# Up projection: the seven-product groups become generators run interleaved, the operand sums move to a scratch slot, and the working-tile counts are rebalanced

A Trainium2 kernel in Tile, reviewed for correctness before it was run.

## The reference

~~~python
import math
import jax, jax.numpy as jnp
from jax import lax
import numpy as np
D_MODEL = 1024
BATCH = 1
SEQ = 1024
DEPTH = 1
N_META = 16
D_MIX = D_MODEL
D_ATTN = D_MIX // 2
D_CONV = D_MIX - D_ATTN
ATTN_HEADS = 4
HEAD_DIM = D_ATTN // (2 * ATTN_HEADS)
V_HEAD_DIM = 2 * HEAD_DIM
ROPE_DIM = HEAD_DIM // 4
ROPE_THETA = 500000.0
CONV_WIDTH = 31
D_FF = 4 * D_MODEL
Q_BLOCK = 128
EPS = 1e-6
N_Q_COLS = ATTN_HEADS * 2 * HEAD_DIM
N_K_COLS = ATTN_HEADS * 2 * HEAD_DIM
N_V_COLS = ATTN_HEADS * V_HEAD_DIM
N_C_COLS = 2 * D_CONV
D_IN = N_Q_COLS + N_K_COLS + N_V_COLS + N_C_COLS
kernel_name = "hymba_diffattn_conformer_hybrid"
def rms_norm(x, g):
    xf = x.astype(jnp.float32)
    y = xf * lax.rsqrt(jnp.mean(xf * xf, axis=-1, keepdims=True) + EPS)
    return (y * g.astype(jnp.float32)).astype(x.dtype)
def layer_norm(x, g, b):
    xf = x.astype(jnp.float32)
    mu = jnp.mean(xf, axis=-1, keepdims=True)
    var = jnp.mean(jnp.square(xf - mu), axis=-1, keepdims=True)
    y = (xf - mu) * lax.rsqrt(var + EPS)
    return (y * g.astype(jnp.float32) + b.astype(jnp.float32)).astype(x.dtype)
def lambda_init(layer_idx):
    return 0.8 - 0.6 * math.exp(-0.3 * layer_idx)
def rope_tables(length):
    inv_freq = ROPE_THETA ** (-jnp.arange(0, ROPE_DIM, 2, dtype=jnp.float32) / ROPE_DIM)
    ang = jnp.arange(length, dtype=jnp.float32)[:, None] * inv_freq[None, :]
    return jnp.cos(ang), jnp.sin(ang)
def apply_partial_rope(t, cos, sin):
    c = cos[None, :, None, None, :].astype(t.dtype)
    s = sin[None, :, None, None, :].astype(t.dtype)
    half = ROPE_DIM // 2
    x1 = t[..., :half]
    x2 = t[..., half:ROPE_DIM]
    rot = jnp.concatenate([x1 * c - x2 * s, x2 * c + x1 * s], axis=-1)
    return jnp.concatenate([rot, t[..., ROPE_DIM:]], axis=-1)
def diff_attention(q, k, v, q_gain, k_gain, lam_q1, lam_k1, lam_q2, lam_k2, subln_gain, lam_init):
    B, L, _ = q.shape
    n_blocks = -(-L // Q_BLOCK)
    Lp = n_blocks * Q_BLOCK
    q = q.reshape(B, L, ATTN_HEADS, 2, HEAD_DIM)
    k = k.reshape(B, L, ATTN_HEADS, 2, HEAD_DIM)
    v = v.reshape(B, L, ATTN_HEADS, V_HEAD_DIM)
    q = rms_norm(q, q_gain)
    k = rms_norm(k, k_gain)
    pad = Lp - L
    q = jnp.pad(q, ((0, 0), (0, pad), (0, 0), (0, 0), (0, 0)))
    k = jnp.pad(k, ((0, 0), (0, pad), (0, 0), (0, 0), (0, 0)))
    v32 = jnp.pad(v, ((0, 0), (0, pad), (0, 0), (0, 0))).astype(jnp.float32)
    cos, sin = rope_tables(Lp)
    q = apply_partial_rope(q, cos, sin)
    k = apply_partial_rope(k, cos, sin)
    lam = (jnp.exp(jnp.sum(lam_q1.astype(jnp.float32) * lam_k1.astype(jnp.float32)))
           - jnp.exp(jnp.sum(lam_q2.astype(jnp.float32) * lam_k2.astype(jnp.float32)))
           + lam_init)
    scale = HEAD_DIM ** -0.5
    key_pos = jnp.arange(Lp)
    def block(i):
        start = i * Q_BLOCK
        qb = lax.dynamic_slice_in_dim(q, start, Q_BLOCK, axis=1)
        s = jnp.einsum('bqhcd,bkhcd->bhcqk', qb, k).astype(jnp.float32) * scale
        q_pos = start + jnp.arange(Q_BLOCK)
        mask = key_pos[None, :] <= q_pos[:, None]
        s = jnp.where(mask[None, None, None], s, -jnp.inf)
        p = jax.nn.softmax(s, axis=-1)
        a = p[:, :, 0] - lam * p[:, :, 1]
        return jnp.einsum('bhqk,bkhe->bqhe', a, v32)
    o = lax.map(block, jnp.arange(n_blocks))
    o = jnp.transpose(o, (1, 0, 2, 3, 4)).reshape(B, Lp, ATTN_HEADS, V_HEAD_DIM)[:, :L]
    o = o.astype(v.dtype)
    o = rms_norm(o, subln_gain) * (1.0 - lam_init)
    return o.reshape(B, L, ATTN_HEADS * V_HEAD_DIM)
def conformer_conv(u, conv_w, conv_b, ln_g, ln_b):
    a, g = jnp.split(u, 2, axis=-1)
    h = a * jax.nn.sigmoid(g)
    h = lax.conv_general_dilated(
        h, conv_w[:, None, :].astype(h.dtype), window_strides=(1,),
        padding=[(CONV_WIDTH - 1, 0)],
        dimension_numbers=('NWC', 'WIO', 'NWC'),
        feature_group_count=D_CONV) + conv_b.astype(h.dtype)
    h = layer_norm(h, ln_g, ln_b)
    return jax.nn.silu(h)
def setup_inputs(seed: int = 0) -> dict:
    key = jax.random.key(seed)
    ks = jax.random.split(key, 20)
    f = jnp.float32
    n = lambda k, shape, s: (jax.random.normal(k, shape, f) * s).astype(f)
    return {
        "x": n(ks[0], (BATCH, SEQ, D_MODEL), 1.0),
        "meta_tokens": n(ks[1], (N_META, D_MODEL), 1.0),
        "norm1_gain": 1.0 + n(ks[2], (DEPTH, D_MODEL), 0.02),
        "w_in": n(ks[3], (DEPTH, D_MODEL, D_IN), D_MODEL ** -0.5),
        "q_norm_gain": 1.0 + n(ks[4], (DEPTH, HEAD_DIM), 0.02),
        "k_norm_gain": 1.0 + n(ks[5], (DEPTH, HEAD_DIM), 0.02),
        "lambda_q1": n(ks[6], (DEPTH, HEAD_DIM), 0.1),
        "lambda_k1": n(ks[7], (DEPTH, HEAD_DIM), 0.1),
        "lambda_q2": n(ks[8], (DEPTH, HEAD_DIM), 0.1),
        "lambda_k2": n(ks[9], (DEPTH, HEAD_DIM), 0.1),
        "subln_gain": 1.0 + n(ks[10], (DEPTH, V_HEAD_DIM), 0.02),
        "conv_w": n(ks[11], (DEPTH, CONV_WIDTH, D_CONV), CONV_WIDTH ** -0.5),
        "conv_b": n(ks[12], (DEPTH, D_CONV), 0.02),
        "conv_ln_gain": 1.0 + n(ks[13], (DEPTH, D_CONV), 0.02),
        "conv_ln_bias": n(ks[14], (DEPTH, D_CONV), 0.02),
        "w_out": n(ks[15], (DEPTH, D_MIX, D_MODEL), D_MIX ** -0.5),
        "norm2_gain": 1.0 + n(ks[16], (DEPTH, D_MODEL), 0.02),
        "w_up": n(ks[17], (DEPTH, D_MODEL, D_FF), D_MODEL ** -0.5),
        "w_down": n(ks[18], (DEPTH, D_FF, D_MODEL), D_FF ** -0.5),
    }
def reference(x, meta_tokens, norm1_gain, w_in, q_norm_gain, k_norm_gain,
              lambda_q1, lambda_k1, lambda_q2, lambda_k2, subln_gain,
              conv_w, conv_b, conv_ln_gain, conv_ln_bias, w_out,
              norm2_gain, w_up, w_down):
    B = x.shape[0]
    meta = jnp.broadcast_to(meta_tokens[None].astype(x.dtype), (B, N_META, D_MODEL))
    h = jnp.concatenate([meta, x], axis=1)
    for l in range(DEPTH):
        hn = rms_norm(h, norm1_gain[l])
        proj = jnp.einsum('bld,de->ble', hn, w_in[l])
        q = proj[..., :N_Q_COLS]
        k = proj[..., N_Q_COLS:N_Q_COLS + N_K_COLS]
        v = proj[..., N_Q_COLS + N_K_COLS:N_Q_COLS + N_K_COLS + N_V_COLS]
        u = proj[..., N_Q_COLS + N_K_COLS + N_V_COLS:]
        attn_out = diff_attention(q, k, v, q_norm_gain[l], k_norm_gain[l],
                                  lambda_q1[l], lambda_k1[l], lambda_q2[l], lambda_k2[l],
                                  subln_gain[l], lambda_init(l))
        conv_out = conformer_conv(u, conv_w[l], conv_b[l],
                                  conv_ln_gain[l], conv_ln_bias[l])
        mixed = jnp.concatenate([attn_out, conv_out], axis=-1)
        h = h + jnp.einsum('ble,ed->bld', mixed, w_out[l])
        hn = rms_norm(h, norm2_gain[l])
        a = jax.nn.relu(jnp.einsum('bld,df->blf', hn, w_up[l]))
        h = h + jnp.einsum('blf,fd->bld', a * a, w_down[l])
    return h[:, N_META:]
_drawn_inputs = setup_inputs
def setup_inputs(seed=0):
    import zlib
    import numpy as np
    out = dict(_drawn_inputs(seed))
    spreads = {}
    factors = {'norm1_gain': 2.851,
     'q_norm_gain': 6.126,
     'k_norm_gain': 5.251,
     'lambda_q1': 4.294,
     'lambda_k2': 8.0,
     'subln_gain': 5.054,
     'conv_b': 4.123,
     'conv_ln_gain': 6.486,
     'conv_ln_bias': 7.658,
     'norm2_gain': 3.51}
    for name, (base, spread) in spreads.items():
        noise = np.random.default_rng([zlib.crc32(name.encode()), seed]).standard_normal(out[name].shape)
        drawn = base * np.exp(spread * noise) if base else spread * noise
        out[name] = __import__('jax').numpy.asarray(drawn.astype(out[name].dtype))
    for name, factor in factors.items():
        out[name] = (out[name] * factor).astype(out[name].dtype)
    return out
~~~

## The kernel before

This version passed the check below.

Parts that the change does not touch are left out, as marked.

~~~python
import math
from contextlib import ExitStack
import concourse.bass as bass
import concourse.tile as tile
from concourse import mybir
from concourse.masks import make_identity
from concourse._compat import with_exitstack
F32 = mybir.dt.float32
F32R = mybir.dt.float32r
BF16 = mybir.dt.bfloat16
AF = mybir.ActivationFunctionType
ALU = mybir.AluOpType
AX = mybir.AxisListType
P = 128
D = 1024
NT = 8
NMETA = 16
NPOS = NMETA + NT * P
NH = 4
HD = 64
TAPS = 31
NF = 4096
EPS = 1e-6
NSLOT = 8
MASKED = -1e30
LATER = -200000
LOOK = 2
UQB = 2
FIN = 3
VPOS = (3,4)
APOSN = (3, 6)
SPOS = (4,6)
VBANK = "ssxxxxxxs"
C0 = -1
W0 = 12
AOUT = (16, 18, 20, 22, 24, 26, 28, 30)
KLAG = 1
YD = (0,2)
LNA = (0,1,2,3,4,5,6,7)
LNS = (0,2)
BLAG = 1
PRI = -150
XPA = (2,)
QG = 3
QDI = 1
WR = 2
W1T = 5
UT = 12
WRB = 2
WSB = 3
WPB = 7
NE = 3
RVB = 4
@with_exitstack
def hybrid_layer_kernel(
    ctx: ExitStack,
    tc: tile.TileContext,
# ... lines 58 to 71 left out
):
    nc = tc.nc
    V, S, T, G = nc.vector, nc.scalar, nc.tensor, nc.gpsimd
    cp = ctx.enter_context(tc.tile_pool(name="cp", bufs=1))
    sp = ctx.enter_context(tc.tile_pool(name="sp", bufs=3))
    big_pool = tc.tile_pool(name="big", bufs=NSLOT, reuse_waits="tile")
    big = big_pool.__enter__()
    dr = ctx.enter_context(tc.tile_pool(name="dr", bufs=1, space=bass.MemoryType.DRAM))
    tr_pool = tc.tile_pool(name="trp", bufs=2, space=bass.MemoryType.PSUM, reuse_waits="tile")
    trp = tr_pool.__enter__()
    ps_a = tc.tile_pool(name="ps_a", bufs=6, space=bass.MemoryType.PSUM, reuse_waits="tile")
    pa = ps_a.__enter__()
    def slot(shape, dt, name):
        return big.tile(shape, dt, tag="slot", name=name)
    def tmp(shape, dt, name):
        return sp.tile(shape, dt, tag="tmp", name=name, bufs=4)
    def small(shape, name, bufs=2):
        return sp.tile(shape, F32, tag=name, name=name, bufs=bufs)
    def tr_bank(name):
        return trp.tile([P, 4, P], F32, tag="tr", name=name)
    RS = G
    warm = cp.tile([P, 1], F32, tag="warm", name="warm")
    G.memset(warm, 0.0)
    S.activation(warm, warm, AF.Exp)
    ident = cp.tile([P, P], F32, tag="ident", name="ident")
    make_identity(nc, ident)
    identb = cp.tile([P, P], BF16, tag="identb", name="identb")
    V.tensor_copy(identb, ident)
    maskb = cp.tile([P, P], BF16, tag="maskb", name="maskb")
# ... lines 101 to 103 left out
    mhalf = cp.tile([P, 8], F32, tag="mhalf", name="mhalf")
    G.memset(mhalf, -0.5)
    def rsqrt_of(dst, ss, eps):
        parts, n = ss.shape
        ms = small([P, 8], "ms", 4)[:parts, :n]
        RS.tensor_scalar(ms, ss, eps, None, ALU.add)
        G.tensor_tensor(out=dst, in0=ms, in1=mhalf[:parts, :n], op=ALU.pow)
    def split(hi, lo, src, eng=None):
        S.activation(hi, src, AF.Copy)
        (eng or V).tensor_tensor(out=lo, in0=src, in1=hi.bitcast(F32), op=ALU.subtract)
    def load_row(w, src, k, gain=None, eng=None):
        raw = sp.tile([P, 512], F32, tag="raw", name="raw", bufs=4)
        nc.sync.dma_start(raw, src[k * P:(k + 1) * P, :])
        if gain is None:
            split(w[:, 0, k, :], w[:, 1, k, :], raw, eng)
# ... lines 119 to 122 left out
    def load_half(src, name, gain=None, pool=None):
        w = (pool or wpool[0]).tile([P, 2, 4, 512], F32R, tag="slot", name=name)
# ... lines 125 to 131 left out
    wp_a = tc.tile_pool(name="wp_a", bufs=2, reuse_waits="tile")
    wpool[0] = wp_a.__enter__()
    yt_pool = tc.tile_pool(name="yt_pool", bufs=1, side="right", reuse_waits="tile")
    ytp = yt_pool.__enter__()
    cv_pool = tc.tile_pool(name="cv_pool", bufs=1, side="right", reuse_waits="tile")
    cvp = cv_pool.__enter__()
    xm = cp.tile([P, 8, 48], F32R, tag="xm", name="xm")
    G.memset(xm.bitcast(F32), 0.0)
    mraw = slot([NMETA, D], F32, "mraw")
    nc.sync.dma_start(mraw, meta)
    xs = [slot([P, 4, D], F32, f"xs{g}") for g in range(2)]
    for t in range(2):
        nc.sync.dma_start(xs[0][:, t, :], x[t * P:(t + 1) * P, :])
    gains = cp.tile([P, 2, 8], F32, tag="gains", name="gains")
    nc.sync.dma_start(gains, ngains)
    xT = []
    for c in range(4):
        xT.append(slot([P, 2, 8, 260], F32R, f"xT{c}"))
    def xcol(t):
        return 4 + P * (t % 2)
    def norm_tile(src, parts, dst, t=-1):
        ss = small([P, 1], "ss")
        junk = sp.tile([P, D], BF16, tag="tmp", name="junk", bufs=4)
        S.activation(junk[:parts, :], src, AF.Square, accum_out=ss[:parts])
        rs = small([P, 1], "rs")
        rsqrt_of(rs[:parts], ss[:parts], D * EPS)
        V.tensor_scalar(src, src, rs[:parts, 0:1], D ** 0.5, ALU.mult, ALU.mult)
        for hf in range(2):
            bank = pa.tile([P, 4, P], F32, tag="mm", name="xtr") if t in XPA else tr_bank("xtr")
            for q in range(4):
                k = hf * 4 + q
                T.transpose(bank[:, q, :parts], src[:, k * P:(k + 1) * P], ident[:parts, :parts])
            dst(hf, bank)
    def meta_dst(hf, bank):
        ks = slice(4 * hf, 4 * hf + 4)
        split(xm[:, ks, 0:NMETA], xm[:, ks, 32:32 + NMETA], bank[:, :, :NMETA])
    norm_tile(mraw, NMETA, meta_dst)
# ... lines 169 to 182 left out
    for t in range(2, 8):
        nc.sync.dma_start(xs[t // 4][:, t % 4, :], x[t * P:(t + 1) * P, :])
    for t in range(2, 8):
        x_tile(t)
    cvec = cp.tile([P, 4, 4], F32, tag="cvec", name="cvec")
    nc.sync.dma_start(cvec, cols)
    cw = cvp.tile([P, 4, TAPS], F32, tag="cw", name="cw")
    nc.sync.dma_start(cw, taps)
    V.tensor_scalar(cw, cw, 0.5, None, ALU.mult)
    lnh = cp.tile([P, 2, 4], F32, tag="lnh", name="lnh")
    V.tensor_scalar(lnh[:, 0, :], cvec[:, :, 1], 0.5, None, ALU.mult)
    V.tensor_scalar(lnh[:, 1, :], cvec[:, :, 2], 0.5, None, ALU.mult)
    gsub = cp.tile([P, 1], F32, tag="gsub", name="gsub")
    V.tensor_scalar(gsub, cvec[:, 0, 3:4], (1.0 - 0.2) * P ** 0.5, None, ALU.mult)
    gq = tmp([P, HD], F32, "gq")
    gk = tmp([P, HD], F32, "gk")
    nc.sync.dma_start(gq, q_gain.partition_broadcast(P))
    nc.sync.dma_start(gk, k_gain.partition_broadcast(P))
    rtab = tmp([P, 9, 2, 8], F32, "rtab")
    nc.sync.dma_start(rtab, rope)
    tab_pool = tc.tile_pool(name="tab_pool", bufs=1, side="right", reuse_waits="tile")
    tbp = tab_pool.__enter__()
    qtab = tbp.tile([P, 9, 2, 16], F32, tag="qtab", name="qtab")
    ktab = tbp.tile([P, 9, 2, 16], F32, tag="ktab", name="ktab")
# ... lines 207 to 213 left out
    gqk = cp.tile([P, HD], F32, tag="gqk", name="gqk")
    V.memset(gqk, 1.0)
    V.tensor_tensor(out=gqk[:, 16:], in0=gq[:, 16:], in1=gk[:, 16:], op=ALU.mult)
    V.tensor_scalar(gqk[:, 16:], gqk[:, 16:], HD ** 0.5, None, ALU.mult)
    lraw = tmp([P, 4, HD], F32, "lraw")
    nc.sync.dma_start(lraw, lams.partition_broadcast(P))
    lpr = tmp([P, 2, HD], F32, "lpr")
    V.tensor_tensor(out=lpr, in0=lraw[:, 0:2, :], in1=lraw[:, 2:4, :], op=ALU.mult)
    lsum = cp.tile([P, 2], F32, tag="lsum", name="lsum")
    V.tensor_reduce(lsum, lpr, axis=AX.X, op=ALU.add)
    lexp = cp.tile([P, 2], F32, tag="lexp", name="lexp")
    S.activation(lexp, lsum, AF.Exp)
    nlam = cp.tile([P, 1], F32, tag="nlam", name="nlam")
    V.tensor_tensor(out=nlam, in0=lexp[:, 1:2], in1=lexp[:, 0:1], op=ALU.subtract)
    V.tensor_scalar(nlam, nlam, -(0.8 - 0.6 * math.exp(-0.3 * 0)), None, ALU.add)
    NK = NPOS // 2
    KO = NMETA // 2
    csum = cvp.tile([P, 4, 15], F32, tag="csum", name="csum")
    V.tensor_tensor(out=csum, in0=cw[:, :, 30:1:-2], in1=cw[:, :, 29::-2], op=ALU.add)
    cb2 = cvp.tile([P, 4], F32, tag="cb2", name="cb2")
    V.tensor_scalar(cb2, cvec[:, :, 0], 2.0, None, ALU.mult)
    yt = ytp.tile([P, 4, NPOS], F32, tag="yt", name="yt")
    def fir(dst, src, k0, tap, n, bias, ka, kb):
# ... lines 237 to 240 left out
        for d in range(1, n):
            lo = max(ka, d)
            o = dst[:, lo - k0:kb - k0]
            V.scalar_tensor_tensor(o, src[:, lo - d:kb - d], tap(d), o, ALU.mult, ALU.add)
    cab = {}
    def conv_taps(j, ka, kb, which):
# ... lines 247 to 253 left out
        with tc.high_priority(offset=LATER):
            if ka == 0:
                cab[j] = [cvp.tile([P, NK - KO + o], F32, tag=n, name=n) for n, o in (("ca", 0), ("cb", 1), ("cc", 0))]
# ... lines 257 to 261 left out
            if "c" in which:
                xs_ = cvp.tile([P, NK], F32, tag="cx", name="cx")
# ... lines 264 to 268 left out
                V.tensor_tensor(out=y[:, :, 1], in0=cc, in1=cb[:, 1:], op=ALU.subtract)
    def three(ps, st, mv, first, last, more=False):
        T.matmul(ps, st[0], mv[0], start=first, stop=False, skip_group_check=more)
        T.matmul(ps, st[0], mv[1], start=False, stop=False, skip_group_check=more)
        T.matmul(ps, st[1], mv[0], start=False, stop=last, skip_group_check=more)
    for jp in range(2):
        if jp == 0:
            wu.append(load_in(4, (big, big)))
            wk_ = load_in(1, (big, None))
        w = wu[jp]
        order = [(0, 0), (0, 1)] if jp == 0 else []
        order += [(c, jj) for jj in range(2) for c in range(4) if (c, jj) not in order]
        for c, jj in order:
            pu = []
            for ag in range(2):
                ps = pa.tile([P, 512], F32, tag="mm", name="pu")[:, :260]
                f0 = 256 * jj + P * ag
                for k in range(8):
                    wk = w[k // 4]
                    three(ps, (wk[:, 0, k % 4, f0:f0 + P], wk[:, 1, k % 4, f0:f0 + P]),
                          (xT[c][:, 0, k, :], xT[c][:, 1, k, :]), k == 0, k == 7)
                pu.append(ps)
            th = tmp([P, 260], F32, "th")
            S.activation(th, pu[1], AF.Tanh, scale=0.5)
            for n0, n1, k0 in ((4, 260, KO + P * c), (0, 4, 2 * c)):
# ... lines 294 to 299 left out
    def proj(w, t, bank=None):
        if bank is None:
            bank = pa.tile([P, 512], F32, tag="mm", name="pq")
        if t is None:
            for k in range(8):
                wk = w[k // 4]
                for part in range(2):
                    T.matmul(bank[:48, :], xm[:, k, :], wk[:, part, k % 4, :],
                             start=k == 0 and part == 0, stop=k == 7 and part == 1)
            both = tmp([P, 512], F32, "pm")[:NMETA, :]
            S.activation(both, bank[32:32 + NMETA, :], AF.Copy)
            V.tensor_tensor(out=both, in0=both, in1=bank[:NMETA, :], op=ALU.add)
            return both
        for k in range(8):
            c0 = xcol(t)
            st = (xT[t // 2][:, 0, k, c0:c0 + P], xT[t // 2][:, 1, k, c0:c0 + P])
            wk = w[k // 4]
            three(bank, st, (wk[:, 0, k % 4, :], wk[:, 1, k % 4, :]), k == 0, k == 7)
        return bank
    def sumsq(ps, n):
        ss = small([P, 8], "ss8")
        for g in range(8):
            junk = sp.tile([P, HD], BF16, tag="junk", name="junk3", bufs=2)
            S.activation(junk[:n], ps[:, g * HD:(g + 1) * HD], AF.Square, accum_out=ss[:n, g:g + 1])
        return ss
    def rope_inplace(v, tab, tt, n):
        m1 = tmp([P, 2, 8, 2, 8], F32, "rot")
        V.tensor_tensor(out=m1[:n].rearrange("p a g h d -> p a g (h d)"),
                        in0=v[:, :, 0:16].unsqueeze(1).broadcast_to([n, 2, 8, 16]),
                        in1=tab[:n, tt].unsqueeze(2).broadcast_to([n, 2, 8, 16]), op=ALU.mult)
        V.tensor_tensor(out=v[:, :, 0:16].rearrange("p g (h d) -> p g h d", h=2),
                        in0=m1[:n, 0], in1=m1[:n, 1, :, ::-1, :], op=ALU.add)
    kst = [slot([P, 4, NPOS], F32R, f"kst{hp}") for hp in range(2)]
    kpend = []
    kn_pool = tc.tile_pool(name="kn_pool", bufs=2, side="right", reuse_waits="tile")
    knp = kn_pool.__enter__()
    def k_front(tt):
# ... lines 337 to 341 left out
        kn = knp.tile([P, 512], F32, tag="kn", name="kn", bufs=KLAG + 1)[:n]
# ... lines 343 to 347 left out
    def k_back(tt, kn):
        n = NMETA if tt == 0 else P
        c0 = 0 if tt == 0 else NMETA + P * (tt - 1)
        for hp in range(2):
            kt = knp.tile([P, 2, 4, HD], F32R, tag="kt", name="kt", bufs=2)[:n]
# ... lines 353 to 359 left out
    for tt in range(9 + KLAG):
        if tt < 9:
            kpend.append(k_front(tt))
        if tt >= KLAG:
            k_back(*kpend.pop(0))
    kn_pool.__exit__(None, None, None)
    wq_ = load_in(0, (None, big))
    qs = slot([P, NT, 512], F32, "qs")
    r8 = cp.tile([P, NT, 8], F32, tag="r8", name="r8")
    for t in range(NT):
# ... lines 370 to 381 left out
    ps_b = tc.tile_pool(name="ps_b", bufs=2, space=bass.MemoryType.PSUM, reuse_waits="tile")
    pb = ps_b.__enter__()
    st_pool = tc.tile_pool(name="st_pool", bufs=1, side="right", reuse_waits="tile")
    stp = st_pool.__enter__()
    def xbank(name):
        return pb.tile([P, 4, P], F32, tag="x", name=name, bufs=2).rearrange("p a b -> p (a b)")
    def vbank(t):
        if VBANK[t] == "x":
            return xbank("pv")
        return pb.tile([P, 1024], F32, tag="s", name="pv")[:, :512]
    state = {}
    def conv_norm(t):
        cs = slice(t * P, (t + 1) * P)
        if t in LNS:
            bank = pb.tile([P, 8, P], F32, tag="s", name="ctrs")[:, 0:4, :]
# ... lines 397 to 413 left out
    def conv_act(hf, j):
# ... lines 415 to 420 left out
        flat = bank.rearrange("p a b -> p (a b)")
        y = tmp([P, 512], F32, "y")
        if j < YD[hf]:
            V.tensor_scalar(y, flat, lnh[:, 0, j:j + 1], lnh[:, 1, j:j + 1], ALU.mult, ALU.add)
        else:
            S.activation(y, flat, AF.Identity, bias=lnh[:, 1, j:j + 1], scale=lnh[:, 0, j:j + 1])
        th = tmp([P, 512], F32, "th2")
        S.activation(th, y, AF.Tanh)
        V.scalar_tensor_tensor(y, th, 1.0, y, ALU.add, ALU.mult)
# ... lines 430 to 432 left out
    def qstack(i, h, pool=None):
        qt = sp.tile([P, 2, 2, 2, HD], F32R, tag="raw", name="qt", bufs=4)
# ... lines 435 to 443 left out
        bank = pb.tile([P, 4, P], F32, tag="x", name="qtr", bufs=2)
        for q in range(4):
            T.transpose(bank[:, q, :], qtf[:, q * P:(q + 1) * P], ident)
        uq = pool.tile([P, 4, P], F32R, tag=f"uq{h}", name=f"uq{h}") if pool else ap.tile([P, 4, P], F32R, tag="uq", name="uq", bufs=UQB)
        S.activation(uq, bank, AF.Copy)
        return uq, bank
    def scores(i, h, uq, bank, pool=None):
        nkeys = NMETA + P * (i + 1)
        n = 4 * (7 - i) + h
        if n < 2:
            pt = pool.tile([P, 2, NPOS], F32, tag=f"pt{n}", name=f"pt{n}")
        elif n % 3 == 2:
            pt = ap.tile([P, 2, NPOS], F32, tag="pt", name="pt", bufs=1)
        else:
            pt = late_pools["pt"].tile([P, 2, NPOS], F32, tag="pt", name="pt", bufs=2)
# ... lines 459 to 461 left out
        def score(ps, c, k0, k1):
            kt = kst[h // 2][:, 2 * (h % 2) + c, :]
            diag = k1 == nkeys
            T.matmul(ps, uq[:, c, :], kt[:, k0:k1], start=True, stop=False)
            T.matmul(ps, uq[:, 2 + c, :], kt[:, k0:k1], start=False, stop=not diag)
            if diag:
                T.matmul(ps[:, k1 - k0 - P:k1 - k0], identb, maskb, start=False, stop=True)
        if nkeys <= 512:
            sps = pb.tile([P, 2, 512], F32, tag="s", name="sps")[:, :, :nkeys]
# ... lines 471 to 481 left out
        for c in range(2):
# ... lines 483 to 491 left out
            sps = pb.tile([P, 1024], F32, tag="s", name="sps")
# ... lines 493 to 515 left out
    def mix(i, h, pt, l1):
# ... lines 517 to 522 left out
        u = ap.tile([P, 2, 9, P], F32R, tag="u", name="u")
        first = (i + 2) % 4 or 4
        groups = [list(range(first))] + [list(range(b, b + 4)) for b in range(first, i + 2, 4)]
        for grp in groups:
# ... lines 527 to 533 left out
    def values(i, h, u):
        if h == 0:
            state["osb"] = tmp([P, NH, P], F32, "osb")
            state["oss"] = small([P, NH], "oss")
        osb, oss = state["osb"], state["oss"]
        ops = pb.tile([P, 4, P], F32, tag="x", name="ops", bufs=2).rearrange("p a b -> p (a b)")[:, :256]
        for b in range(i + 2):
            vb = (vs[(b - 1) // 4][:, (b - 1) % 4] if b else vm)[:, h]
            T.matmul(ops, u[:, 0, b, :], vb.rearrange("p a e -> p (a e)"), start=b == 0, stop=False)
            T.matmul(ops[:, 0:P], u[:, 1, b, :], vb[:, 0, :], start=False, stop=b == i + 1)
        ob = ap.tile([P, P], F32, tag="ob", name="ob")
        S.activation(ob, ops[:, P:2 * P], AF.Copy)
        V.tensor_tensor(out=osb[:, h, :], in0=ops[:, 0:P], in1=ob, op=ALU.add)
        S.activation(ob, osb[:, h, :], AF.Square, accum_out=oss[:, h:h + 1])
    def finish(i, osb, oss):
        if i % 4 == 3:
            ma[i // 4] = (aux if i == 7 else big).tile([P, 2, NH, 512], F32R, tag="slot", name=f"ma{i // 4}")
# ... lines 551 to 561 left out
        mt = ma[i // 4]
        cs = slice((i % 4) * P, (i % 4) * P + P)
        S.activation(mt[:, 0, :, cs], bank, AF.Identity, scale=gsub[:, 0:1])
        V.scalar_tensor_tensor(mt[:, 1, :, cs], bank, gsub[:, 0:1], mt[:, 0, :, cs].bitcast(F32),
                               ALU.mult, ALU.subtract)
    def wout(e, nh, rows):
        if 0 in rows:
            state[e, nh] = big.tile([P, 2, 4, 512], F32R, tag="slot", name=f"wo{e}{nh}")
# ... lines 570 to 572 left out
    def half_out(pool, m, w, t):
        if pool is pb:
            ps = pb.tile([P, 4, P], F32, tag="x", name="po", bufs=2).rearrange("p a b -> p (a b)")
        else:
            ps = pool.tile([P, 512], F32, tag="mm", name="po")
        cs = slice((t % 4) * P, (t % 4) * P + P)
        src = m[t // 4]
        for e in range(4):
            three(ps, (src[:, 0, e, cs], src[:, 1, e, cs]), (w[:, 0, e, :], w[:, 1, e, :]), e == 0, e == 3)
        return ps
    cvo = {}
    def conv_out(t, nh):
        if t == 0 and (1, nh) not in state:
            wout(1, nh, range(4))
        ps = half_out(pb, mc, state[1, nh], t)
        xr = sp.tile([P, 512], F32, tag="raw", name="xr", bufs=4)
        nc.sync.dma_start(xr, x[t * P:(t + 1) * P, 512 * nh:512 * nh + 512])
        st = tmp([P, 512], F32, "cvo")
        V.tensor_tensor(out=st, in0=xr, in1=ps, op=ALU.add)
        cvo[t, nh] = dr.tile([P, 512], F32, tag=f"cvo{t}{nh}", name=f"cvo{t}{nh}")
        nc.sync.dma_start(cvo[t, nh], st)
    h2d = [dr.tile([P, D], F32, tag=f"h2d{t}", name=f"h2d{t}") for t in range(NT)]
    h2t = {}
    ssq = cp.tile([P, NT, 2], F32, tag="ssq", name="ssq")
    rs2 = cp.tile([P, NT], F32, tag="rs2", name="rs2")
    def attn_out(pool, t, nh, keep=None):
        if keep is None:
            hs = tmp([P, 512], F32, "hs")
        else:
            hs = keep.tile([P, 512], F32, tag="ut", name="h2k", bufs=UT)
            h2t.setdefault(t, []).append(hs)
        nc.sync.dma_start(hs, cvo[t, nh])
        ps = half_out(pool, ma, state[0, nh], t)
        V.tensor_tensor(out=hs, in0=hs, in1=ps, op=ALU.add)
        nc.sync.dma_start(h2d[t][:, 512 * nh:512 * nh + 512], hs)
        S.activation(ps, hs, AF.Square, scale=D ** -0.5, accum_out=ssq[:, t, nh:nh + 1])
        if nh:
# ... lines 610 to 613 left out
    for t in range(NT):
        ps = proj(wv_, t, vbank(t))
        if t % 4 == 0:
            vs.append(slot([P, 4, NH, 2, P], F32R, f"vs{t // 4}"))
        dst = vs[t // 4][:, t % 4]
        pv = ps.rearrange("p (h e) -> p h e", h=NH)
# ... lines 620 to 629 left out
        for h in range(2):
            if t == SPOS[h]:
                uqs.append(qstack(7, h, stp))
                pend.append(scores(7, h, *uqs.pop(0), stp))
    psm = proj(wv_, None, vbank(NT))
    wp_a.__exit__(None, None, None)
    at_pool = tc.tile_pool(name="at_pool", bufs=2, reuse_waits="tile")
    ap = at_pool.__enter__()
    vm = ap.tile([P, NH, 2, P], F32R, tag="vm", name="vm", bufs=1)
# ... lines 639 to 642 left out
    for k, (t, nh) in enumerate([(t, nh) for nh in range(2) for t in range(NT)]):
        fill_at.setdefault(C0 + k, []).append((conv_out, t, nh))
    for k in range(8):
        fill_at.setdefault(W0 + k // WR, []).append((wout, 0, k // 4, [k % 4]))
    for k, n in enumerate(AOUT):
        fill_at.setdefault(n, []).append((attn_out, pb, 7 - k // 2, k % 2))
    mixed, done, aux = [], [], None
    late_pools = {}
    def ahead(n):
        for m in [n + LOOK + 1] if n else [2, 3]:
            if m < len(units):
                uqs.append(qstack(*units[m]))
        if n + LOOK < len(units):
            pend.append(scores(*units[n + LOOK], *uqs.pop(0)))
    for h in range(2):
        if SPOS[h] >= NT:
            uqs.append(qstack(7, h, stp))
            pend.append(scores(7, h, *uqs.pop(0), stp))
    for n in range(-1, len(units) + BLAG):
        if n < 0:
# ... lines 663 to 666 left out
        if n != 1:
            ahead(n)
        if n == 0 and APOSN[1] >= NT:
            for j in range(4):
                conv_act(1, j)
        if n < len(units):
            mixed.append(mix(*units[n], *pend.pop(0)))
        if n == 1:
            st_pool.__exit__(None, None, None)
            yt_pool.__exit__(None, None, None)
            aux_pool = tc.tile_pool(name="aux", bufs=1, side="right", reuse_waits="tile")
            aux = aux_pool.__enter__()
            ap2 = tc.tile_pool(name="ap2", bufs=2, reuse_waits="tile")
            late_pools["pt"] = ap2.__enter__()
            ahead(1)
        if n >= BLAG:
            i, h = units[n - BLAG]
            values(i, h, mixed.pop(0))
            if h == NH - 1:
                done.append((n + FIN, i, state["osb"], state["oss"]))
            if done and (n >= done[0][0] or n - BLAG == len(units) - 1):
                finish(*done.pop(0)[1:])
        with tc.high_priority(offset=PRI):
# ... lines 690 to 694 left out
    ps_c = tc.tile_pool(name="ps_c", bufs=6, space=bass.MemoryType.PSUM, reuse_waits="tile")
    pcm = ps_c.__enter__()
    aux_pool.__exit__(None, None, None)
    up_pool = tc.tile_pool(name="up_pool", bufs=1, reuse_waits="tile")
    up = up_pool.__enter__()
    NG = NF // 256
    def col(t):
        return P * (t % 4)
    def cell(name, tag="ut", bufs=UT):
        return up.tile([P, 4, P], F32, tag=tag, name=name, bufs=bufs)
    def row(name, tag="ut", bufs=UT):
        return up.tile([P, 512], F32, tag=tag, name=name, bufs=bufs)
    def halves(hi, lo, src, eng=None):
        S.activation(hi, src, AF.Copy)
        (eng or V).tensor_tensor(out=lo, in0=src, in1=hi.bitcast(F32), op=ALU.subtract)
    def sub(eng, out, a, b):
        eng.tensor_tensor(out=out, in0=a, in1=b, op=ALU.subtract)
    def add(eng, out, a, b):
        eng.tensor_tensor(out=out, in0=a, in1=b, op=ALU.add)
    hn = {}
    hraw = slot([P, 2, 4, 512], F32, "hraw")
    def normed(t):
        if t in h2t:
            hv = h2t[t]
        else:
            h2 = up.tile([P, D], F32, tag="wr", name="h2t", bufs=WRB)
            nc.sync.dma_start(h2, h2d[t])
            hv = h2[:, :512], h2[:, 512:]
        banks = []
        for kf in range(2):
            xn = sp.tile([P, 512], F32, tag="raw", name="xn", bufs=4)
            V.tensor_scalar(xn, hv[kf], rs2[:, t:t + 1], None, ALU.mult)
            bank = pcm.tile([P, 4, P], F32, tag="mm", name="htr")
            for q in range(4):
                T.transpose(bank[:, q, :], xn[:, q * P:(q + 1) * P], ident)
            banks.append(bank)
        return banks
    def operand(name):
        hn[name] = slot([P, 2, 4, 512], F32R, "hn" + name)
    def parts(name, t):
        return hn[name][:, 0, :, col(t):col(t) + P], hn[name][:, 1, :, col(t):col(t) + P]
    def norm_first(t):
        for j, (name, bank) in enumerate(zip(("11", "21"), normed(t))):
            if t == 7:
                operand(name)
            S.activation(hraw[:, j, :, col(t):col(t) + P], bank, AF.Copy)
            halves(*parts(name, t), bank)
    def norm_second(t):
        if t == 3:
            for name in ("t2", "t4", "t3", "t1", "22"):
                operand(name)
        r11, r21 = [hraw[:, j, :, col(t):col(t) + P] for j in range(2)]
        b12, b22 = normed(t)
        t1, t2, t3, t4 = [cell(n) for n in ("t1", "t2", "t3", "t4")]
        sub(V, t1, b12, r11)
        sub(V, t2, b22, t1)
        halves(*parts("t2", t), t2)
        sub(V, t4, t2, r21)
        halves(*parts("t4", t), t4)
        sub(V, t3, t2, r11)
        halves(*parts("t3", t), t3)
        halves(*parts("t1", t), t1)
        halves(*parts("22", t), b22)
    wu = {}
    def wload(g, j, n):
        r = up.tile([P, 4, n], F32, tag="wr", name="wr", bufs=WRB, padded_shape=[P, 4, 256])
        nc.sync.dma_start(r, w_up[512 * j:512 * j + 512, 256 * g:256 * g + n].rearrange("(k p) f -> p k f", p=P))
        if n == P:
            G.tensor_tensor(out=r, in0=r, in1=gains[:, 1, 4 * j:4 * j + 4].unsqueeze(2).broadcast_to([P, 4, P]), op=ALU.mult)
        for k in range(4) if n > P else ():
            S.activation(r[:, k, :], r[:, k, :], AF.Copy, scale=gains[:, 1, 4 * j + k:4 * j + k + 1])
        return r
    def wpair(g, n, v, eng=None):
        pair = up.tile([P, 2, 4, P], F32R, tag="wp", name="wp", bufs=WPB)
        wu[g, n] = pair[:, 0], pair[:, 1]
        halves(*wu[g, n], v, eng)
    def prep_early(g):
        wpair(g, 1, wload(g, 0, P), G)
        wpair(g, 2, wload(g, 1, P), G)
    def up_prep(g):
        l1, l2 = [wload(g, j, 256) for j in range(2)]
        l11, l21, l12, l22 = l1[:, :, :P], l1[:, :, P:], l2[:, :, :P], l2[:, :, P:]
        if g >= NE:
            wpair(g, 1, l11)
            wpair(g, 2, l12)
        s1, s2, s4 = [cell(n, "ws", WSB) for n in ("s1", "s2", "s4")]
        add(V, s1, l21, l22)
        sub(V, s2, s1, l11)
        wpair(g, 6, s2)
        wpair(g, 4, l22)
        wpair(g, 5, s1)
        sub(V, l21, l11, l21)
        wpair(g, 7, l21)
        sub(V, s4, l12, s2)
        wpair(g, 3, s4)
    XOF = {1: "11", 2: "21", 3: "22", 4: "t4", 5: "t1", 6: "t2", 7: "t3"}
    def up_product(g, n, ps, first):
        hi, lo = wu.pop((g, n))
        mv = hn[XOF[n]]
        for k in range(4):
            three(ps, (hi[:, k, :], lo[:, k, :]), (mv[:, 0, k, :], mv[:, 1, k, :]), first and k == 0, k == 3, not first)
    def bank(name):
        return pcm.tile([P, 512], F32, tag="mm", name=name)
    def snap(ps):
        r = sp.tile([P, 512], F32, tag="raw", name="sn", bufs=4)
        S.activation(r, ps, AF.Copy)
        return r
    def relu2(c):
        S.activation(c, c, AF.Relu)
        S.activation(c, c, AF.Square)
    asp = {(n, b): dr.tile([P, 4, 512], F32, tag=f"as{n}{b}", name=f"as{n}{b}") for b in range(4) for n in range(1, 8)}
    wsp = {(n, b): dr.tile([P, 4, 512], F32, tag=f"ws{n}{b}", name=f"ws{n}{b}") for b in range(4) for n in range(4, 8)}
    def down_sums(g, after):
        r = slot([P, 2, 2, D], F32, "wdr")
        V.tensor_copy(r[:, 0, 0, 0:1], after[:, 0:1])
        nc.sync.dma_start(r, w_down[256 * g:256 * g + 512, :].rearrange("(q j p) n -> p q j n", j=2, p=P))
        r11, r12, r21, r22 = [r[:, :, j, 512 * k:512 * k + 512] for j in range(2) for k in range(2)]
        sub(V, r11, r12, r11)
        sub(V, r12, r22, r12)
        sub(V, r22, r22, r11)
        sub(V, r21, r22, r21)
        for n, v in ((6, r22), (4, r21), (7, r12), (5, r11)):
            nc.sync.dma_start(wsp[n, g // 4][:, g % 4:g % 4 + 2, :], v)
    def up_last(st):
        g, s2, pw, a = st
        up_product(g, 3, pw, False)
        a21 = row("a21")
        add(V, a21, s2, pw)
        relu2(a21)
        a11, a12, a22 = a
        s1, s2, s4 = [tmp([P, 512], F32, n) for n in ("as1", "as2", "as4")]
        add(V, s1, a21, a22)
        sub(V, s2, s1, a11)
        sub(V, a21, a11, a21)
        sub(V, s4, a12, s2)
        for n, v in ((1, a11), (2, a12), (4, a22), (5, s1), (6, s2), (7, a21), (3, s4)):
            if n > 1 or g >= NE:
                nc.sync.dma_start(asp[n, g // 4][:, g % 4, :], v)
    es = [dr.tile([P, 512], F32, tag=f"es{g}", name=f"es{g}") for g in range(NE)]
    def up_early(g):
        px = bank("px")
        up_product(g, 1, px, True)
        s1 = row("s1")
        S.activation(s1, px, AF.Copy)
        nc.sync.dma_start(es[g], s1)
        up_product(g, 2, px, False)
        a11 = row("a11")
        S.activation(a11, px, AF.Relu)
        S.activation(a11, a11, AF.Square)
        nc.sync.dma_start(asp[1, g // 4][:, g % 4, :], a11)
    late = [(7 - k // 2, k % 2) for k in range(len(AOUT), 16)]
    def late_out(n):
        for _ in range(n):
            tn = late.pop(0)
            attn_out(pcm, *tn, keep=up)
    prep_early(0)
    for t in (7, 6):
        norm_first(t)
    late_out(2)
    for t in (5, 4):
        norm_first(t)
    prep_early(1)
    late_out(2)
    up_early(0)
    prep_early(2)
    late_out(2)
    norm_second(3)
    up_early(1)
    late_out(2)
    norm_second(2)
    norm_second(1)
    up_prep(0)
    norm_second(0)
    for g in range(3, NE):
        prep_early(g)
        up_early(g - 1)
    up_early(NE - 1)
    sums_at = {(8 * k) // 5: 2 * k for k in range(8)}
    held = None
    for g in range(NG):
        if g < NE:
            s1, a11 = row("s1"), row("a11")
            nc.sync.dma_start(s1, es[g])
            nc.sync.dma_start(a11, asp[1, g // 4][:, g % 4, :])
        else:
            px = bank("px")
            up_product(g, 1, px, True)
            s1 = snap(px)
            py = bank("py")
            up_product(g, 2, py, True)
            a11 = row("a11")
            add(V, a11, s1, py)
            relu2(a11)
        if held:
            up_last(held)
        if g >= NE:
            up_product(g, 6, px, False)
            s2 = snap(px)
        else:
            px = bank("px")
            up_product(g, 6, px, True)
            s2 = sp.tile([P, 512], F32, tag="raw", name="sn", bufs=4)
            add(V, s2, s1, px)
        if g + 1 < NG:
            up_prep(g + 1)
        pz = bank("pz")
        up_product(g, 4, pz, True)
        a12 = row("a12")
        S.activation(a12, pz, AF.Copy)
        pw = bank("pw")
        up_product(g, 5, pw, True)
        a22 = row("a22")
        S.activation(a22, pw, AF.Copy)
        up_product(g, 7, px, False)
        if g >= NE:
            sub(V, a12, px, a12)
            add(V, a22, a22, px)
        else:
            sub(V, a12, s1, a12)
            add(V, a22, a22, s1)
            add(V, a12, a12, px)
            add(V, a22, a22, px)
        relu2(a12)
        relu2(a22)
        held = g, s2, pw, (a11, a12, a22)
        if g in sums_at:
            down_sums(sums_at[g], s2)
        if g == NG - 1:
            gate = a22
    up_last(held)
    up_pool.__exit__(None, None, None)
    ps_c.__exit__(None, None, None)
    tr_pool.__exit__(None, None, None)
    pd = ctx.enter_context(tc.tile_pool(name="ps_d", bufs=4, space=bass.MemoryType.PSUM, reuse_waits="tile"))
    dn_pool = tc.tile_pool(name="dn_pool", bufs=1, reuse_waits="tile")
    dn = dn_pool.__enter__()
    kept = {n: dn.tile([P, 4, 512], F32, tag=f"kept{n}", name=f"kept{n}") for n in range(3)}
# ... lines 932 to 937 left out
    def split_block(v):
        pair = slot([P, 2, 4, 512], F32R, "pair")
        halves(pair[:, 0], pair[:, 1], v)
        return pair[:, 0], pair[:, 1]
    def hrow(i, k, m):
        t = (7, 6, 5, 4)[m] - 4 * i
        hr = dn.tile([P, 512], F32, tag="hr", name="hr", bufs=6)
        nc.sync.dma_start(hr, h2d[t][:, 512 * k:512 * k + 512])
        return hr
    def result(i, k, m, v, ps):
        t = (7, 6, 5, 4)[m] - 4 * i
        add(V, v, v, ps)
        nc.sync.dma_start(out[t * P:(t + 1) * P, 512 * k:512 * k + 512], v)
    banks = {}
    def down_done(n, m):
        x, y = banks["px", m], banks.get(("py", m))
        k0, k1, k2 = [kept[i][:, m, :] for i in range(3)]
        if n == 1:
            add(V, k0, hrow(0, 0, m), x)
        elif n == 2:
            result(0, 0, m, k0, y)
        elif n == 6:
            add(V, k1, hrow(0, 1, m), x)
        elif n == 4:
            sub(V, k0, hrow(1, 0, m), y)
        elif n == 7:
            add(V, k2, hrow(1, 1, m), x)
            result(1, 0, m, k0, x)
        elif n == 5:
            result(1, 1, m, k2, y)
        else:
            result(0, 1, m, k1, y)
    step = 0
    for n in (1, 2, 6, 4, 7, 5, 3):
        which = "px" if n in (1, 6, 7) else "py"
        fresh = n not in (6, 7, 3)
        for b in range(4):
            if step < 2:
                raw = slot([P, 2, 4, 512], F32, "rv")
                wv, av = raw[:, 0], raw[:, 1]
                if step:
                    V.tensor_copy(wv[:, 0, 0:1], gate[:, 0:1])
                    V.tensor_copy(av[:, 0, 0:1], gate[:, 0:1])
            else:
                wv, av = [dn.tile([P, 4, 512], F32, tag="rv", name="rv", bufs=RVB) for _ in range(2)]
            nc.sync.dma_start(wv, weights(n, b))
            nc.sync.dma_start(av, asp[n, b])
            wh, wl = split_block(wv)
            ah, al = split_block(av)
            for m in range(4):
                if b == 0 and fresh:
                    banks[which, m] = pd.tile([P, 512], F32, tag=which, name=which)
                ps = banks[which, m]
                c = 3 - m
                cs = slice(c * P, (c + 1) * P)
                for q in range(4):
                    three(ps, (ah[:, q, cs], al[:, q, cs]), (wh[:, q, :], wl[:, q, :]),
                          fresh and b == 0 and q == 0, b == 3 and q == 3, not fresh)
                if b == 3:
                    down_done(n, m)
# ... lines 998 to 1000 left out
def kernel(**inputs):
# ... lines 1002 to 1035 left out
    ]
    nc = bacc.Bacc("TRN2", target_bir_lowering=False, num_devices=1, dynamic_dma_scratch_size=512)
    arrays, args = {}, []
    for name, a in arrs:
        a = np.ascontiguousarray(a)
        arrays[f"in_{name}"] = a
        args.append(nc.dram_tensor(f"in_{name}", a.shape, mybir.dt.from_np(a.dtype), kind="ExternalInput").ap())
    args.append(nc.dram_tensor("out_0", (NT * P, D), F32, kind="ExternalOutput").ap())
# ... lines 1044 to 1048 left out
~~~

## The change

The change aims to keep TensorE busy at the start of the up projection by running groups 0 and 1 interleaved. Weight preparation and group work become generators, so for groups 0 and 1 `up_prep` makes its operand pairs step by step. The activation sums move out of "ut" cells into one scratch slot, and `norm_third` builds "t4", "t1" and "t3" from it in half-width passes. Buffer counts are redistributed: fewer "ut" and "wp" tiles, more "wr" and "ws" tiles, and a small "er" tag for the early groups' reloads.

~~~diff
--- before.py
+++ after.py
@@ -44,12 +44,12 @@
 QG = 3
 QDI = 1
 WR = 2
 W1T = 5
-UT = 12
-WRB = 2
-WSB = 3
-WPB = 7
+UT = 7
+WRB = 4
+WSB = 4
+WPB = 6
 NE = 3
 RVB = 4
 @with_exitstack
 def hybrid_layer_kernel(
@@ -738,24 +738,35 @@
             if t == 7:
                 operand(name)
             S.activation(hraw[:, j, :, col(t):col(t) + P], bank, AF.Copy)
             halves(*parts(name, t), bank)
+    scr = []
     def norm_second(t):
         if t == 3:
-            for name in ("t2", "t4", "t3", "t1", "22"):
-                operand(name)
-        r11, r21 = [hraw[:, j, :, col(t):col(t) + P] for j in range(2)]
+            scr.append(slot([P, 2, 4, 512], F32, "scr"))
+            operand("t2")
+            operand("22")
+        r11, t1, t2 = [v[:, :, col(t):col(t) + P] for v in (hraw[:, 0], scr[0][:, 0], scr[0][:, 1])]
         b12, b22 = normed(t)
-        t1, t2, t3, t4 = [cell(n) for n in ("t1", "t2", "t3", "t4")]
         sub(V, t1, b12, r11)
         sub(V, t2, b22, t1)
         halves(*parts("t2", t), t2)
-        sub(V, t4, t2, r21)
-        halves(*parts("t4", t), t4)
-        sub(V, t3, t2, r11)
-        halves(*parts("t3", t), t3)
-        halves(*parts("t1", t), t1)
         halves(*parts("22", t), b22)
+    def norm_third():
+        for name in ("t4", "t1", "t3"):
+            operand(name)
+            for c in (256, 0):
+                cs = slice(c, c + 256)
+                r11, r21, t1, t2 = [v[:, :, cs] for v in (hraw[:, 0], hraw[:, 1], scr[0][:, 0], scr[0][:, 1])]
+                hi, lo = hn[name][:, 0, :, cs], hn[name][:, 1, :, cs]
+                if name == "t4":
+                    sub(V, r21, t2, r21)
+                    halves(hi, lo, r21)
+                elif name == "t1":
+                    halves(hi, lo, t1)
+                else:
+                    sub(V, t2, t2, r11)
+                    halves(hi, lo, t2)
     wu = {}
     def wload(g, j, n):
         r = up.tile([P, 4, n], F32, tag="wr", name="wr", bufs=WRB, padded_shape=[P, 4, 256])
         nc.sync.dma_start(r, w_up[512 * j:512 * j + 512, 256 * g:256 * g + n].rearrange("(k p) f -> p k f", p=P))
@@ -776,18 +787,22 @@
         l11, l21, l12, l22 = l1[:, :, :P], l1[:, :, P:], l2[:, :, :P], l2[:, :, P:]
         if g >= NE:
             wpair(g, 1, l11)
             wpair(g, 2, l12)
-        s1, s2, s4 = [cell(n, "ws", WSB) for n in ("s1", "s2", "s4")]
+        s1, s2 = [cell(n, "ws", WSB) for n in ("s1", "s2")]
         add(V, s1, l21, l22)
         sub(V, s2, s1, l11)
         wpair(g, 6, s2)
+        yield
         wpair(g, 4, l22)
+        yield
         wpair(g, 5, s1)
+        yield
         sub(V, l21, l11, l21)
         wpair(g, 7, l21)
-        sub(V, s4, l12, s2)
-        wpair(g, 3, s4)
+        yield
+        sub(V, s2, l12, s2)
+        wpair(g, 3, s2)
     XOF = {1: "11", 2: "21", 3: "22", 4: "t4", 5: "t1", 6: "t2", 7: "t3"}
     def up_product(g, n, ps, first):
         hi, lo = wu.pop((g, n))
         mv = hn[XOF[n]]
@@ -814,23 +829,8 @@
         sub(V, r22, r22, r11)
         sub(V, r21, r22, r21)
         for n, v in ((6, r22), (4, r21), (7, r12), (5, r11)):
             nc.sync.dma_start(wsp[n, g // 4][:, g % 4:g % 4 + 2, :], v)
-    def up_last(st):
-        g, s2, pw, a = st
-        up_product(g, 3, pw, False)
-        a21 = row("a21")
-        add(V, a21, s2, pw)
-        relu2(a21)
-        a11, a12, a22 = a
-        s1, s2, s4 = [tmp([P, 512], F32, n) for n in ("as1", "as2", "as4")]
-        add(V, s1, a21, a22)
-        sub(V, s2, s1, a11)
-        sub(V, a21, a11, a21)
-        sub(V, s4, a12, s2)
-        for n, v in ((1, a11), (2, a12), (4, a22), (5, s1), (6, s2), (7, a21), (3, s4)):
-            if n > 1 or g >= NE:
-                nc.sync.dma_start(asp[n, g // 4][:, g % 4, :], v)
     es = [dr.tile([P, 512], F32, tag=f"es{g}", name=f"es{g}") for g in range(NE)]
     def up_early(g):
         px = bank("px")
         up_product(g, 1, px, True)
@@ -846,37 +846,36 @@
     def late_out(n):
         for _ in range(n):
             tn = late.pop(0)
             attn_out(pcm, *tn, keep=up)
-    prep_early(0)
+    late_out(2)
     for t in (7, 6):
         norm_first(t)
     late_out(2)
     for t in (5, 4):
         norm_first(t)
+    prep_early(0)
     prep_early(1)
+    late_out(2)
+    norm_second(3)
     late_out(2)
     up_early(0)
     prep_early(2)
-    late_out(2)
-    norm_second(3)
+    norm_second(2)
     up_early(1)
-    late_out(2)
-    norm_second(2)
+    preps = [up_prep(g) for g in range(2)]
+    for p in preps:
+        next(p)
     norm_second(1)
-    up_prep(0)
     norm_second(0)
-    for g in range(3, NE):
-        prep_early(g)
-        up_early(g - 1)
-    up_early(NE - 1)
-    sums_at = {(8 * k) // 5: 2 * k for k in range(8)}
-    held = None
-    for g in range(NG):
+    up_early(2)
+    for p in preps:
+        next(p)
+    norm_third()
+    def group(g):
         if g < NE:
-            s1, a11 = row("s1"), row("a11")
+            s1 = row("s1", "er", 3)
             nc.sync.dma_start(s1, es[g])
-            nc.sync.dma_start(a11, asp[1, g // 4][:, g % 4, :])
         else:
             px = bank("px")
             up_product(g, 1, px, True)
             s1 = snap(px)
@@ -884,45 +883,79 @@
             up_product(g, 2, py, True)
             a11 = row("a11")
             add(V, a11, s1, py)
             relu2(a11)
-        if held:
-            up_last(held)
+        yield
         if g >= NE:
             up_product(g, 6, px, False)
             s2 = snap(px)
         else:
             px = bank("px")
             up_product(g, 6, px, True)
             s2 = sp.tile([P, 512], F32, tag="raw", name="sn", bufs=4)
             add(V, s2, s1, px)
-        if g + 1 < NG:
-            up_prep(g + 1)
+        yield
         pz = bank("pz")
         up_product(g, 4, pz, True)
         a12 = row("a12")
         S.activation(a12, pz, AF.Copy)
+        yield
         pw = bank("pw")
         up_product(g, 5, pw, True)
         a22 = row("a22")
         S.activation(a22, pw, AF.Copy)
+        yield
         up_product(g, 7, px, False)
-        if g >= NE:
+        if g < NE:
+            sub(V, a12, s1, a12)
+            add(V, a12, a12, px)
+            add(V, a22, a22, s1)
+        else:
             sub(V, a12, px, a12)
-            add(V, a22, a22, px)
-        else:
-            sub(V, a12, s1, a12)
-            add(V, a22, a22, s1)
-            add(V, a12, a12, px)
-            add(V, a22, a22, px)
+        add(V, a22, a22, px)
         relu2(a12)
         relu2(a22)
-        held = g, s2, pw, (a11, a12, a22)
+        if g == NG - 1:
+            gate.append(a22)
+        yield
+        up_product(g, 3, pw, False)
+        a21 = row("a21")
+        add(V, a21, s2, pw)
+        relu2(a21)
+        if g < NE:
+            a11 = row("a11", "er", 3)
+            nc.sync.dma_start(a11, asp[1, g // 4][:, g % 4, :])
+        s1, s2, s4 = [tmp([P, 512], F32, n) for n in ("as1", "as2", "as4")]
+        add(V, s1, a21, a22)
+        sub(V, s2, s1, a11)
+        sub(V, a21, a11, a21)
+        sub(V, s4, a12, s2)
+        for n, v in ((1, a11), (2, a12), (4, a22), (5, s1), (6, s2), (7, a21), (3, s4)):
+            if n > 1 or g >= NE:
+                nc.sync.dma_start(asp[n, g // 4][:, g % 4, :], v)
         if g in sums_at:
-            down_sums(sums_at[g], s2)
-        if g == NG - 1:
-            gate = a22
-    up_last(held)
+            down_sums(sums_at[g], a21)
+        yield
+    sums_at = {(8 * k) // 5: 2 * k for k in range(8)}
+    gate = []
+    run = [group(g) for g in range(NG)]
+    for k in range(5):
+        for g in range(2):
+            next(run[g])
+            if k and k < 4:
+                next(preps[g], None)
+        if k == 2:
+            list(up_prep(2))
+    for g in range(2, NG):
+        next(run[g])
+        for p in range(0 if g == 2 else g - 1, g):
+            next(run[p])
+        next(run[g])
+        if g + 1 < NG:
+            list(up_prep(g + 1))
+        for _ in range(3):
+            next(run[g])
+    next(run[NG - 1])
     up_pool.__exit__(None, None, None)
     ps_c.__exit__(None, None, None)
     tr_pool.__exit__(None, None, None)
     pd = ctx.enter_context(tc.tile_pool(name="ps_d", bufs=4, space=bass.MemoryType.PSUM, reuse_waits="tile"))
@@ -975,10 +1008,10 @@
             if step < 2:
                 raw = slot([P, 2, 4, 512], F32, "rv")
                 wv, av = raw[:, 0], raw[:, 1]
                 if step:
-                    V.tensor_copy(wv[:, 0, 0:1], gate[:, 0:1])
-                    V.tensor_copy(av[:, 0, 0:1], gate[:, 0:1])
+                    V.tensor_copy(wv[:, 0, 0:1], gate[0][:, 0:1])
+                    V.tensor_copy(av[:, 0, 0:1], gate[0][:, 0:1])
             else:
                 wv, av = [dn.tile([P, 4, 512], F32, tag="rv", name="rv", bufs=RVB) for _ in range(2)]
             nc.sync.dma_start(wv, weights(n, b))
             nc.sync.dma_start(av, asp[n, b])
~~~

## The check

The check is the build for the chip, then a run in the instruction-level simulator with its race detector on. The run must end, and the outputs must be finite and agree with the reference within bounds. The ways it can end:

A. it passes
B. a data race: two accesses to the same memory (SBUF, PSUM or DRAM) that nothing orders, a PSUM bank conflict among them
C. a semaphore race: a wait that different increments can meet, or an increment or clear that is not ordered with a wait and can change what the wait sees
D. deadlock or hang: instructions wait on each other for ever, whether the build finds the cycle, the simulator stops, or the run times out
E. NaN or inf turns up in an output or on the way
F. wrong values: finite, but they differ from the reference by more than the check allows
G. a read of memory that was never written or still holds another tile's data, or an access out of bounds
H. the build refuses the kernel: no space, an operand or instruction that the hardware rules do not allow, or a check of the builder such as low-precision accumulation
I. the chip stops the program with an error

## The review, before the run

**Big slots (8), the tightest resource.** `ma0`, `wo00` and `wo01` are held until the last `late_out`. `hraw`, "11" and "21" bring the count to 6, and `scr` and "t2" to 8.

- "22" then waits for `wo00`. `attn_out(0, 0)` frees it and needs neither "22" nor a ninth slot. `attn_out(0, 1)` frees two more, for "t4" and "t1".
- "t3" is a ninth tile beside `hraw, 11, 21, scr, t2, 22, t4, t1`, so it must inherit `hraw`'s slot.
- `hraw`'s last reader is the `c == 0` pass of `sub(V, t2, t2, r11)`. In code it stands after the `c == 256` pass of `halves(hi, lo, t2)`, whose first write is the one waiting for the slot.
- The later `sub` touches columns 0:256 and the blocked copy reads 256:512, so it can run first and release `hraw`. This holds only if dependencies distinguish interleaved column halves of `scr`. A bounding-range test would close a cycle.

This place deserves the least trust. The earlier version already relied on ready work passing a write blocked on a slot: its "t3" waited for a later `late_out`.

**"ut" (7).** Eight `h2k` tiles are written. The eighth, (0,1), needs a (3,*) tile, which `normed(3)` reads earlier in the code. Then six are held. `s1` is the seventh, and its store frees it for `a11`. In the groups, `a11, a21, a12, a22` of two neighbouring groups stay within 7.

**"wp" (6).** The order is (0,6) (1,6) (0,4) (1,4) (0,5) (1,5) (0,7) (1,7), then (2,6) (2,4) (2,5) (2,7) (2,3), then (0,3) (1,3).

- When `list(up_prep(2))` starts, the 5s and 7s of groups 0 and 1 are held. (2,6) and (2,4) fill the tag.
- The two products 5 free slots for (2,5) and (2,7). The two products 7 free slots for (2,3) and (0,3).
- Product (0,3) frees a slot for (1,3). It precedes group 2's products and needs none of them.
- From group 3 on, four old pairs plus (g+1,1) and (g+1,2) fill the tag. Products 4, 5 and 7, then the next group's step 1, release the rest.

**"wr" and "ws" (4 each).** `up_prep(2)` takes the two `l1` slots released by `wpair(g, 7, l21)` and the two `s1` slots released by `wpair(g, 5, s1)`. Both precede it in code. The in-place `sub(V, s2, l12, s2)` follows the reads by `wpair(g, 6, s2)`.

**"er" (3).** The order is s1(0), s1(1), s1(2), a11(0). s1(0) ends in step 5, before a11(0) loads. "raw" and "tmp" (4 each) also fit.

**Generator counts.** `up_prep` takes five advances: two before `norm_third`, then `k` = 1, 2, 3, the last with a default. Each pair exists before its `wu.pop`. `group` yields six times: five in the first loop and one delayed for groups 0 and 1, and 1+1+3+1 for later groups.

**PSUM.** Interleaving holds px0, px1, pw0 and pw1 plus up to two transient pz, within 6 banks. Each accumulator has its own bank. `first` is set once per bank, so the bit clearing described in the Trainium skill's "PSUM — Partial Sum Buffer" cannot hit another group. The copy of `pw` before product 3 is unchanged.

**SBUF.** up_pool is 14336+16384+8192+24576+6144 = 69632 bytes. The unchanged dn_pool (kept, hr, rv) also totals 69632 over the same lower pools, so it fits.

**Numerics.** t4 = t2−r21 is formed before t2 becomes t2−r11, and t1 is untouched. `s2` is read by `add(V, a21, s2, pw)` before the name is rebound. The arithmetic matches the earlier version.

**DRAM and gate.** `es` and `asp` are tracked tiles, written before they are read. `gate[0]` is read after the pool exits, as `gate` was before. `down_sums` finds the slot that `scr` gives back.

Chances: A 79, B 2, C 1, D 11, E 1, F 2, G 2, H 2, I 0.

Forecast: A

## The result

The version passed the check. It also gave the right result on a Trainium2 chip.

## An earlier try

An earlier version of this change deadlocked:

~~~text
DeadlockException: Deadlock detected!
Tile a21_6695 (needed by I-6696, InstTensorTensor from kernel.py::713) is waiting for a slot of tag 'ut' of pool 'up_pool' (bufs=8); all of that tag's slots are held by a11_6487, a11_6491, a11_6680, a12_6543, a12_6562, a22_6614, a22_6633, s1_6679.
Tile wr_7290 (needed by I-7291, InstDMACopy from kernel.py::772) is waiting for a slot of tag 'wr' (without tag= or offset=, a tile's tag is its name) of pool 'up_pool' (bufs=4); all of that tag's slots are held by wr_6942, wr_6948, wr_7116, wr_7122.
Tile py_6882 (needed by I-6883, InstMatmult from kernel.py::271) is waiting for a slot of tag 'mm' of pool 'ps_c' (bufs=6); all of that tag's slots are held by pw_6601, pw_6620, pw_6832, px_6763, px_6867, pz_6817.
Tile sn_6940 (needed by I-6941, InstActivation from kernel.py::815) is waiting for a slot of tag 'raw' of pool 'sp' (bufs=4); all of that tag's slots are held by sn_6507, sn_6525, sn_6776, sn_6880.
[cut]
~~~

From that version to this one:

~~~diff
--- before.py
+++ after.py
@@ -39,22 +39,22 @@
 LNA = (0,1,2,3,4,5,6,7)
 LNS = (0,2)
 BLAG = 1
 PRI = -150
 XPA = (2,)
 QG = 3
 QDI = 1
 WR = 2
 W1T = 5
-UT = 8
+UT = 7
 WRB = 4
 WSB = 4
-WPB = 7
+WPB = 6
 NE = 3
 RVB = 4
 @with_exitstack
 def hybrid_layer_kernel(
     ctx: ExitStack,
     tc: tile.TileContext,
     x: bass.AP,
     meta: bass.AP,
     w_in: bass.AP,
@@ -867,21 +867,20 @@
         next(p)
     norm_second(1)
     norm_second(0)
     up_early(2)
     for p in preps:
         next(p)
     norm_third()
     def group(g):
         if g < NE:
-            s1, a11 = row("s1"), row("a11")
+            s1 = row("s1", "er", 3)
             nc.sync.dma_start(s1, es[g])
-            nc.sync.dma_start(a11, asp[1, g // 4][:, g % 4, :])
         else:
             px = bank("px")
             up_product(g, 1, px, True)
             s1 = snap(px)
             py = bank("py")
             up_product(g, 2, py, True)
             a11 = row("a11")
             add(V, a11, s1, py)
             relu2(a11)
@@ -916,18 +915,21 @@
         relu2(a12)
         relu2(a22)
         if g == NG - 1:
             gate.append(a22)
         yield
         up_product(g, 3, pw, False)
         a21 = row("a21")
         add(V, a21, s2, pw)
         relu2(a21)
+        if g < NE:
+            a11 = row("a11", "er", 3)
+            nc.sync.dma_start(a11, asp[1, g // 4][:, g % 4, :])
         s1, s2, s4 = [tmp([P, 512], F32, n) for n in ("as1", "as2", "as4")]
         add(V, s1, a21, a22)
         sub(V, s2, s1, a11)
         sub(V, a21, a11, a21)
         sub(V, s4, a12, s2)
         for n, v in ((1, a11), (2, a12), (4, a22), (5, s1), (6, s2), (7, a21), (3, s4)):
             if n > 1 or g >= NE:
                 nc.sync.dma_start(asp[n, g // 4][:, g % 4, :], v)
         if g in sums_at:
~~~

## Why

**The "ut" tag where groups 0, 1 and 2 meet.** The earlier try decides this place. There every group below `NE` took both `s1` and `a11` from "ut" in its first step.

In code order, groups 0 and 1 run five steps each. Group 2's first step writes `s1_6679` and `a11_6680`, and then group 0's sixth step writes the first `a21`, `a21_6695`. At that write the message lists eight holders: an `a11`, an `a12` and an `a22` each for groups 0 and 1, plus group 2's `s1` and `a11`.

- Group 0's `a11`, `a12` and `a22` are read after `a21` in the same step. Group 1's are read in its own sixth step, which comes next, and group 2's `a11` in its sixth step, later still.
- Group 2's `s1` is last read by `add(V, a22, a22, s1)`. That step needs `a12` and `a22` of group 2, which are "ut" tiles first written after `a21_6695`, and one tag is served in code order.

All holders therefore end after the waiter, and eight slots could not serve nine tiles. The `py` and `sn` lines of the message fit as consequences: `pw_6601`, `pw_6620`, `sn_6507` and `sn_6525` are the `pw` and `s2` that the blocked `add(V, a21, s2, pw)` of groups 0 and 1 would read. The `wr` line is not traced further, and the message is cut.

**What the new tag does.** `s1 = row("s1", "er", 3)` leaves "ut", and `a11 = row("a11", "er", 3)` is loaded only in step six.

- At the same point "ut" holds `a12` and `a22` of groups 0 and 1, four tiles. The two `a21` make six, and group 2's `a12` makes seven.
- Group 2's `a22` needs one of group 0's tiles, which its stores release without needing group 2's `a22`.
- In "er", group 0's `a11` is the fourth tile. It takes a slot of `s1(0)` or `s1(1)`, both last read in step five, earlier in code. Group 2's `a11` stands in code after every read by groups 0 and 1.

Three "er" tiles cost 6144 bytes. One "ut" tile less and one "wp" tile less give back 2048 + 4096, so the pool stays at 69632 bytes.

**"wp" (6).** From (2,5) on, many pairs wait for products that come after them in code, but those products need only pairs written earlier. (1,3) waits for product (0,3), which does not need it.

**Big slots.** By the count of visible tiles, "t3" is the ninth beside eight. Its first copy, for columns 256 on, waits for `hraw`. The last reader, `sub(V, t2, t2, r11)` for columns 0 on, stands after that copy in code and touches other columns of `scr`. The build passed, which fits the subtraction going ahead.

**Values.** `for name in ("t4", "t1", "t3")` keeps t4 before the in-place `sub(V, t2, t2, r11)`. With "t3" first, t4 would have r11 subtracted as well and be finite but wrong (not run).

**Not settled.** No run shows whether moving only `s1`, or only delaying `a11`, would have been enough. No schedule is shown that proves which slot "t3" took.

## On a chip

The reloads of `es` and `asp` must wait until their stores have completed: the Trainium skill's "DMA: Bandwidth & Descriptors" says that a completed semaphore, not a shared queue, orders two DMAs. Both are tiles of the pool `dr`, so Tile tracks these dependencies, and the check's race detector covers DRAM. This version also gave the right result on a Trainium2 chip; nothing shown says how often it was run there.

## The review in hindsight

The forecast was right. The "er" paragraph holds a step that it needs: "s1(0) ends in step 5, before a11(0) loads." The "wp" tag is counted pair by pair, and that count holds.

One real flaw is in the "ut" count. "`a11, a21, a12, a22` of two neighbouring groups stay within 7" describes the steady state only. At the first handover three groups are open: four tiles of groups 0 and 1, two `a21`, then group 2's `a12` and `a22`, eight in all. The eighth is served by group 0's stores, so the conclusion survives, but the sentence does not prove it. This handover is where the earlier try deadlocked.

The review also stops the "er" order at a11(0); a11(1) and a11(2) had to be placed as well. It gave least trust to `hraw` and "t3". That was a fair doubt about a copy that stands before its slot's last reader, and the passing build closed it.

## What to carry to other kernels

When groups are interleaved or a last step is delayed, count each tag at the handover between the start-up trips and the steady loop, not only for two neighbouring trips. List the holders in code order; if all of them are released after the waiting first write, and by work that needs the waiting tile or later tiles of the same tag, the build finds a deadlock. Loading a reloaded operand just before its use, under a tag of its own, removes it from that count, but the new tag needs a count of its own, and its bytes must be found elsewhere.
